# Layer-0 context attention scores: plain fp32 operands in place of the split q/k pairs, and a smaller q_x buffer

A Trainium2 kernel in raw Bass, reviewed for correctness before it was run.

## The reference

~~~python
import math
import jax, jax.numpy as jnp
from jax import lax
import numpy as np
D_MODEL = 2048
BATCH = 1
SEQ = 256
DEPTH = 2
GRID_W = 64
CTX_LEN = 256
D_MIX = D_MODEL
D_CONV = D_MIX // 4
D_ATTN = D_MIX // 2
D_POOL = D_MIX // 4
N_HEADS = 8
V_DIM = D_ATTN // N_HEADS
QK_DIM = V_DIM // 2
ATTN_SCALE = QK_DIM ** -0.5
Q_BLOCK = 128
CONV_W = 3
POOL_WINDOWS = (2, 4, 8, 16)
N_POOL_GROUPS = 4
POOL_GROUP = D_POOL // N_POOL_GROUPS
ROPE_THETA = 10000.0
LN_EPS = 1e-5
RMS_EPS = 1e-5
DEEPNORM_ALPHA = (2 * DEPTH) ** 0.25
DEEPNORM_BETA = (8 * DEPTH) ** -0.25
SPLIT_SIZES = (D_CONV, D_CONV, D_CONV, D_CONV, D_ATTN, D_ATTN, D_ATTN, D_ATTN, D_POOL, D_POOL)
SPLIT_POINTS = tuple(int(s) for s in np.cumsum(SPLIT_SIZES)[:-1])
D_IN = sum(SPLIT_SIZES)
ATT_K_OFF = 4 * D_CONV + D_ATTN
ATT_V_END = 4 * D_CONV + 3 * D_ATTN
def _layernorm(x, g, b):
    xf = x.astype(jnp.float32)
    mu = jnp.mean(xf, axis=-1, keepdims=True)
    var = jnp.mean(jnp.square(xf - mu), axis=-1, keepdims=True)
    return ((xf - mu) * lax.rsqrt(var + LN_EPS) * g + b).astype(x.dtype)
def _qk_heads(t):
    return t.reshape(t.shape[0], t.shape[1], N_HEADS, 2, QK_DIM)
def _v_heads(t):
    return t.reshape(t.shape[0], t.shape[1], N_HEADS, V_DIM)
def _rope_axial(x, rows, cols):
    half = QK_DIM // 2
    n = half // 2
    inv = ROPE_THETA ** (-jnp.arange(n, dtype=jnp.float32) / n)
    def rot(v, pos):
        ang = pos.astype(jnp.float32)[:, None] * inv
        cos = jnp.cos(ang)[None, :, None, None, :]
        sin = jnp.sin(ang)[None, :, None, None, :]
        v1, v2 = v[..., :n], v[..., n:]
        return jnp.concatenate([v1 * cos - v2 * sin, v1 * sin + v2 * cos], axis=-1)
    xf = x.astype(jnp.float32)
    return jnp.concatenate([rot(xf[..., :half], rows), rot(xf[..., half:], cols)], axis=-1).astype(x.dtype)
def _diff_attn(qb, k_all, v_all, lam):
    s = jnp.einsum('bqhid,bkhid->bhiqk', qb.astype(jnp.float32) * ATTN_SCALE, k_all.astype(jnp.float32))
    p = jax.nn.softmax(s, axis=-1)
    a = p[:, :, 0] - lam * p[:, :, 1]
    return jnp.einsum('bhqk,bkhe->bqhe', a.astype(v_all.dtype), v_all)
def _diff_subln(o, g, lam_init):
    of = o.astype(jnp.float32)
    y = of * lax.rsqrt(jnp.mean(jnp.square(of), axis=-1, keepdims=True) + RMS_EPS) * g * (1.0 - lam_init)
    return y.reshape(o.shape[0], o.shape[1], D_ATTN).astype(o.dtype)
def _short_conv(u, b_gate, c_gate, g, w):
    v = c_gate * u
    T = u.shape[1]
    vp = jnp.pad(v, ((0, 0), (1, 1), (0, 0)))
    y = vp[:, :T] * w[0] + vp[:, 1:T + 1] * w[1] + vp[:, 2:] * w[2]
    return jax.nn.silu(g) * (b_gate * y)
def _multiscale_pool(u, g, pool_w_l, pool_scale_l):
    B, T, _ = u.shape
    ug = u.reshape(B, T, N_POOL_GROUPS, POOL_GROUP).astype(jnp.float32)
    csum = jnp.concatenate([jnp.zeros_like(ug[:, :1]), jnp.cumsum(ug, axis=1)], axis=1)
    t = jnp.arange(T)
    diffs = []
    for gi, w in enumerate(POOL_WINDOWS):
        lo = jnp.clip(t - w // 2, 0, T)
        hi = jnp.clip(t + w - w // 2, 0, T)
        mean = (csum[:, hi, gi] - csum[:, lo, gi]) / (hi - lo).astype(jnp.float32)[None, :, None]
        diffs.append(mean - ug[:, :, gi])
    d = jnp.stack(diffs, axis=2).astype(u.dtype)
    y = jnp.einsum('btgc,gcd->btgd', d, pool_w_l).reshape(B, T, D_POOL) * pool_scale_l
    return jax.nn.silu(g) * y
def _mix_output(parts, att, lam_init, conv_w_l, subln_g_l, pool_w_l, pool_scale_l, w_out_l):
    cu, cb, cc, cg, _q, _k, _v, ag, pu, pg = parts
    y_conv = _short_conv(cu, cb, cc, cg, conv_w_l)
    y_attn = jax.nn.silu(ag) * _diff_subln(att, subln_g_l, lam_init)
    y_pool = _multiscale_pool(pu, pg, pool_w_l, pool_scale_l)
    return jnp.concatenate([y_conv, y_attn, y_pool], axis=-1) @ w_out_l
def first_inputs(seed: int = 0) -> dict:
    key = jax.random.key(seed)
    ks = jax.random.split(key, 18)
    f32 = jnp.float32
    def nrm(k, shape, s):
        return s * jax.random.normal(k, shape, f32)
    return {
        'x': nrm(ks[0], (BATCH, SEQ, D_MODEL), 1.0),
        'c': nrm(ks[1], (BATCH, D_MODEL), 1.0),
        'ctx': nrm(ks[2], (BATCH, CTX_LEN, D_MODEL), 1.0),
        'c_ctx': nrm(ks[3], (D_MODEL,), 1.0),
        'w_mod': nrm(ks[4], (DEPTH, D_MODEL, 3 * D_MODEL), 0.5 * D_MODEL ** -0.5),
        'b_mod': nrm(ks[5], (DEPTH, 3 * D_MODEL), 0.02),
        'w_in': nrm(ks[6], (DEPTH, D_MODEL, D_IN), D_MODEL ** -0.5),
        'conv_w': nrm(ks[7], (DEPTH, CONV_W, D_CONV), CONV_W ** -0.5),
        'lam_q1': nrm(ks[8], (DEPTH, QK_DIM), 0.1),
        'lam_k1': nrm(ks[9], (DEPTH, QK_DIM), 0.1),
        'lam_q2': nrm(ks[10], (DEPTH, QK_DIM), 0.1),
        'lam_k2': nrm(ks[11], (DEPTH, QK_DIM), 0.1),
        'subln_g': 1.0 + nrm(ks[12], (DEPTH, V_DIM), 0.02),
        'pool_w': nrm(ks[13], (DEPTH, N_POOL_GROUPS, POOL_GROUP, POOL_GROUP), POOL_GROUP ** -0.5),
        'pool_scale': 1.0 + nrm(ks[14], (DEPTH, D_POOL), 0.02),
        'w_out': nrm(ks[15], (DEPTH, D_MIX, D_MODEL), DEEPNORM_BETA * D_MIX ** -0.5),
        'ln_g': 1.0 + nrm(ks[16], (DEPTH, D_MODEL), 0.02),
        'ln_b': nrm(ks[17], (DEPTH, D_MODEL), 0.02),
    }
def first_block(x, c, ctx, c_ctx, w_mod, b_mod, w_in, conv_w, lam_q1, lam_k1, lam_q2, lam_k2,
              subln_g, pool_w, pool_scale, w_out, ln_g, ln_b):
    B, L, _ = x.shape
    ROWS = L // GRID_W
    rows = jnp.repeat(jnp.arange(ROWS, dtype=jnp.int32), GRID_W)
    cols = jnp.broadcast_to(jnp.arange(GRID_W, dtype=jnp.int32)[None, :], (ROWS, GRID_W)).reshape(-1)
    n_blk = L // Q_BLOCK
    xl, xc = x, ctx
    for l in range(DEPTH):
        last = l == DEPTH - 1
        sh_l, sc_l, g_l = jnp.split(jax.nn.silu(c) @ w_mod[l] + b_mod[l], 3, axis=-1)
        sh_c, sc_c, g_c = jnp.split(jax.nn.silu(c_ctx) @ w_mod[l] + b_mod[l], 3, axis=-1)
        hl = xl * (1.0 + sc_l[:, None, :]) + sh_l[:, None, :]
        hc = xc * (1.0 + sc_c) + sh_c
        lam_init = 0.8 - 0.6 * math.exp(-0.3 * l)
        lam = (jnp.exp(jnp.sum(lam_q1[l].astype(jnp.float32) * lam_k1[l].astype(jnp.float32)))
               - jnp.exp(jnp.sum(lam_q2[l].astype(jnp.float32) * lam_k2[l].astype(jnp.float32)))
               + lam_init)
        parts_l = jnp.split(hl @ w_in[l], SPLIT_POINTS, axis=-1)
        ql = _rope_axial(_qk_heads(parts_l[4]), rows, cols)
        kl = _rope_axial(_qk_heads(parts_l[5]), rows, cols)
        vl = _v_heads(parts_l[6])
        if last:
            kc, vc = jnp.split(hc @ w_in[l][:, ATT_K_OFF:ATT_V_END], 2, axis=-1)
            parts_c = None
        else:
            parts_c = jnp.split(hc @ w_in[l], SPLIT_POINTS, axis=-1)
            kc, vc = parts_c[5], parts_c[6]
        kc = _qk_heads(kc)
        vc = _v_heads(vc)
        k_all = jnp.concatenate([kc, kl], axis=1)
        v_all = jnp.concatenate([vc, vl], axis=1)
        q_blocks = ql.reshape(B, n_blk, Q_BLOCK, N_HEADS, 2, QK_DIM).swapaxes(0, 1)
        att_l = lax.map(lambda qb: _diff_attn(qb, k_all, v_all, lam), q_blocks)
        att_l = att_l.swapaxes(0, 1).reshape(B, L, N_HEADS, V_DIM)
        out_l = _mix_output(parts_l, att_l, lam_init, conv_w[l], subln_g[l], pool_w[l], pool_scale[l], w_out[l])
        xl_new = _layernorm(DEEPNORM_ALPHA * xl + g_l[:, None, :] * out_l, ln_g[l], ln_b[l])
        if not last:
            att_c = _diff_attn(_qk_heads(parts_c[4]), kc, vc, lam)
            out_c = _mix_output(parts_c, att_c, lam_init, conv_w[l], subln_g[l], pool_w[l], pool_scale[l], w_out[l])
            xc = _layernorm(DEEPNORM_ALPHA * xc + g_c * out_c, ln_g[l], ln_b[l])
        xl = xl_new
    return xl
DEPTH_2 = 1
HEAD_DIM = 128
N_HEADS_MOBA = D_MODEL // (2 * HEAD_DIM)
N_HEADS_FOX = D_MODEL // (2 * HEAD_DIM)
MOBA_WIDTH = N_HEADS_MOBA * HEAD_DIM
FOX_WIDTH = N_HEADS_FOX * HEAD_DIM
MOBA_BLOCK = 256
MOBA_TOPK = 3
MOBA_Q_CHUNK = 64
FOX_Q_BLOCK = 128
D_FF = 4 * D_MODEL
RMS_EPS_2 = 1e-6
IN_WIDTHS = (MOBA_WIDTH, MOBA_WIDTH, MOBA_WIDTH,
             FOX_WIDTH, FOX_WIDTH, FOX_WIDTH,
             N_HEADS_FOX,
             D_MODEL, D_MODEL)
D_IN_2 = sum(IN_WIDTHS)
def rms_norm(x, g):
    xf = x.astype(jnp.float32)
    y = xf * lax.rsqrt(jnp.mean(xf * xf, axis=-1, keepdims=True) + RMS_EPS_2)
    return (y * g.astype(jnp.float32)).astype(x.dtype)
def split_heads(t, n_heads):
    b, s, _ = t.shape
    return t.reshape(b, s, n_heads, HEAD_DIM).transpose(0, 2, 1, 3)
def merge_heads(t):
    b, h, s, d = t.shape
    return t.transpose(0, 2, 1, 3).reshape(b, s, h * d)
def to_chunks(a, c):
    a = a.reshape(a.shape[:2] + (a.shape[2] // c, c) + a.shape[3:])
    return jnp.moveaxis(a, 2, 0)
def from_chunks(a):
    a = jnp.moveaxis(a, 0, 2)
    return a.reshape(a.shape[:2] + (a.shape[2] * a.shape[3],) + a.shape[4:])
def alibi_slopes(n_heads):
    return jnp.exp2(-8.0 * jnp.arange(1, n_heads + 1, dtype=jnp.float32) / n_heads)
def moba_attention(q, k, v):
    b, h, s, d = q.shape
    s_pad = -(-s // MOBA_BLOCK) * MOBA_BLOCK
    pad = ((0, 0), (0, 0), (0, s_pad - s), (0, 0))
    q, k, v = jnp.pad(q, pad), jnp.pad(k, pad), jnp.pad(v, pad)
    nb = s_pad // MOBA_BLOCK
    n_sel = min(MOBA_TOPK, nb)
    scale = HEAD_DIM ** -0.5
    slopes = alibi_slopes(h)[None, :, None]
    kb = k.reshape(b, h, nb, MOBA_BLOCK, d)
    vb = v.reshape(b, h, nb, MOBA_BLOCK, d)
    kmean = jnp.mean(kb.astype(jnp.float32), axis=3)
    gate = jnp.einsum('bhtd,bhnd->bhtn', q.astype(jnp.float32), kmean)
    q_blk = jnp.arange(s_pad) // MOBA_BLOCK
    past = jnp.arange(nb)[None, :] < q_blk[:, None]
    gate = jnp.where(past, gate, -jnp.inf)
    top_vals, sel = lax.top_k(gate, n_sel)
    valid = jnp.isfinite(top_vals)
    bi = jnp.arange(b)[:, None, None, None]
    hi = jnp.arange(h)[None, :, None, None]
    blk_off = jnp.arange(MOBA_BLOCK)
    def chunk(args):
        ci, qc, selc, validc = args
        q_pos = ci * MOBA_Q_CHUNK + jnp.arange(MOBA_Q_CHUNK)
        own = (ci * MOBA_Q_CHUNK) // MOBA_BLOCK
        k_own = lax.dynamic_index_in_dim(kb, own, axis=2, keepdims=False)
        v_own = lax.dynamic_index_in_dim(vb, own, axis=2, keepdims=False)
        dist_own = (q_pos[:, None] - (own * MOBA_BLOCK + blk_off)[None, :])
        s_own = jnp.einsum('bhcd,bhsd->bhcs', qc, k_own).astype(jnp.float32) * scale
        s_own = s_own - slopes[..., None] * jnp.abs(dist_own).astype(jnp.float32)
        s_own = jnp.where(dist_own >= 0, s_own, -jnp.inf)
        k_sel = kb[bi, hi, selc]
        v_sel = vb[bi, hi, selc]
        s_sel = jnp.einsum('bhcd,bhcjsd->bhcjs', qc, k_sel).astype(jnp.float32) * scale
        sel_pos = selc[..., None] * MOBA_BLOCK + blk_off
        dist_sel = jnp.abs(q_pos[None, None, :, None, None] - sel_pos).astype(jnp.float32)
        s_sel = s_sel - slopes[..., None, None] * dist_sel
        s_sel = jnp.where(validc[..., None], s_sel, -jnp.inf)
        c, j = selc.shape[2], selc.shape[3]
        scores = jnp.concatenate([s_sel.reshape(b, h, c, j * MOBA_BLOCK), s_own], axis=-1)
        p = jax.nn.softmax(scores, axis=-1).astype(v.dtype)
        p_sel = p[..., :j * MOBA_BLOCK].reshape(b, h, c, j, MOBA_BLOCK)
        p_own = p[..., j * MOBA_BLOCK:]
        return (jnp.einsum('bhcjs,bhcjsd->bhcd', p_sel, v_sel)
                + jnp.einsum('bhcs,bhsd->bhcd', p_own, v_own))
    nc = s_pad // MOBA_Q_CHUNK
    out = lax.map(chunk, (jnp.arange(nc), to_chunks(q, MOBA_Q_CHUNK),
                          to_chunks(sel, MOBA_Q_CHUNK), to_chunks(valid, MOBA_Q_CHUNK)))
    return from_chunks(out)[:, :, :s]
def forgetting_attention(q, k, v, f_logit, b_forget):
    b, h, s, d = q.shape
    scale = HEAD_DIM ** -0.5
    log_f = jax.nn.log_sigmoid(f_logit.astype(jnp.float32) + b_forget.astype(jnp.float32))
    c = jnp.cumsum(log_f, axis=1).transpose(0, 2, 1)
    key_pos = jnp.arange(s)
    def chunk(args):
        ci, qc, cq = args
        sc = jnp.einsum('bhcd,bhsd->bhcs', qc, k).astype(jnp.float32) * scale
        sc = sc + cq[..., None] - c[:, :, None, :]
        q_pos = ci * FOX_Q_BLOCK + jnp.arange(FOX_Q_BLOCK)
        sc = jnp.where(q_pos[:, None] >= key_pos[None, :], sc, -jnp.inf)
        p = jax.nn.softmax(sc, axis=-1).astype(v.dtype)
        return jnp.einsum('bhcs,bhsd->bhcd', p, v)
    nc = s // FOX_Q_BLOCK
    cq = c.reshape(b, h, nc, FOX_Q_BLOCK).transpose(2, 0, 1, 3)
    out = lax.map(chunk, (jnp.arange(nc), to_chunks(q, FOX_Q_BLOCK), cq))
    return from_chunks(out)
def second_inputs(seed: int = 0) -> dict:
    key = jax.random.key(seed)
    ks = jax.random.split(key, 11)
    f32 = jnp.float32
    def normal(k, shape, scale):
        return jax.random.normal(k, shape, f32) * scale
    return {
        "x": normal(ks[0], (BATCH, SEQ, D_MODEL), 1.0),
        "norm_mix_g": 1.0 + normal(ks[1], (D_MODEL,), 0.02),
        "w_in": normal(ks[2], (D_MODEL, D_IN_2), D_MODEL ** -0.5),
        "b_forget": 2.0 + normal(ks[3], (N_HEADS_FOX,), 0.5),
        "w_proj_a": normal(ks[4], (MOBA_WIDTH, D_MODEL), MOBA_WIDTH ** -0.5),
        "w_proj_b": normal(ks[5], (FOX_WIDTH, D_MODEL), FOX_WIDTH ** -0.5),
        "w_out": normal(ks[6], (D_MODEL, D_MODEL), D_MODEL ** -0.5),
        "norm_mlp_g": 1.0 + normal(ks[7], (D_MODEL,), 0.02),
        "w_up": normal(ks[8], (D_MODEL, D_FF), D_MODEL ** -0.5),
        "w_down": normal(ks[9], (D_FF, D_MODEL), D_FF ** -0.5),
        "norm_final_g": 1.0 + normal(ks[10], (D_MODEL,), 0.02),
    }
def second_block(x, norm_mix_g, w_in, b_forget, w_proj_a, w_proj_b, w_out,
              norm_mlp_g, w_up, w_down, norm_final_g):
    split_idx = list(np.cumsum(IN_WIDTHS)[:-1])
    for _ in range(DEPTH_2):
        hn = rms_norm(x, norm_mix_g)
        z = hn @ w_in
        q_a, k_a, v_a, q_b, k_b, v_b, f_logit, g_a, g_b = jnp.split(z, split_idx, axis=-1)
        a = moba_attention(split_heads(q_a, N_HEADS_MOBA), split_heads(k_a, N_HEADS_MOBA),
                           split_heads(v_a, N_HEADS_MOBA))
        bfx = forgetting_attention(split_heads(q_b, N_HEADS_FOX), split_heads(k_b, N_HEADS_FOX),
                                   split_heads(v_b, N_HEADS_FOX), f_logit, b_forget)
        a = merge_heads(a) @ w_proj_a
        bfx = merge_heads(bfx) @ w_proj_b
        merged = jax.nn.sigmoid(g_a) * a + jax.nn.sigmoid(g_b) * bfx
        x = x + merged @ w_out
        hm = rms_norm(x, norm_mlp_g)
        x = x + jnp.square(jax.nn.relu(hm @ w_up)) @ w_down
    return rms_norm(x, norm_final_g)
def setup_inputs(seed=0):
    out = dict(first_inputs(seed))
    for name, value in second_inputs(seed + 1).items():
        if name != "x":
            out[name + "_2"] = value
    return out
def reference(
    x, c, ctx, c_ctx, w_mod, b_mod, w_in, conv_w, lam_q1, lam_k1, lam_q2, lam_k2, subln_g,
    pool_w, pool_scale, w_out, ln_g, ln_b, norm_mix_g_2, w_in_2, b_forget_2, w_proj_a_2,
    w_proj_b_2, w_out_2, norm_mlp_g_2, w_up_2, w_down_2, norm_final_g_2,
):
    x = first_block(
        x, c, ctx, c_ctx, w_mod, b_mod, w_in, conv_w, lam_q1, lam_k1, lam_q2, lam_k2, subln_g,
        pool_w, pool_scale, w_out, ln_g, ln_b,
    )
    return second_block(
        x, norm_mix_g_2, w_in_2, b_forget_2, w_proj_a_2, w_proj_b_2, w_out_2, norm_mlp_g_2,
        w_up_2, w_down_2, norm_final_g_2,
    )
_drawn_inputs = setup_inputs
def setup_inputs(seed=0):
    import zlib
    import numpy as np
    out = dict(_drawn_inputs(seed))
    spreads = {}
    factors = {'ctx': 2.933,
     'b_mod': 5.718,
     'lam_q1': 8.0,
     'lam_k1': 8.0,
     'lam_q2': 8.0,
     'lam_k2': 8.0,
     'subln_g': 8.0,
     'pool_scale': 8.0,
     'norm_mix_g_2': 5.645,
     'norm_mlp_g_2': 3.241,
     'norm_final_g_2': 2.764}
    for name, (base, spread) in spreads.items():
        noise = np.random.default_rng([zlib.crc32(name.encode()), seed]).standard_normal(out[name].shape)
        drawn = base * np.exp(spread * noise) if base else spread * noise
        out[name] = __import__('jax').numpy.asarray(drawn.astype(out[name].dtype))
    for name, factor in factors.items():
        out[name] = (out[name] * factor).astype(out[name].dtype)
    return out
~~~

## The kernel before

This version passed the check below.

Parts that the change does not touch are left out, as marked.

~~~python
import math
from contextlib import ExitStack
import numpy as np
import concourse.bass as bass
from concourse import mybir
F32 = mybir.dt.float32
F32R = mybir.dt.float32r
ALU = mybir.AluOpType
ACT = mybir.ActivationFunctionType
AX = mybir.AxisListType.X
P = 128
D = 2048
TOK = 256
WIDE = 2 * TOK
KT = D // P
LAYERS = 2
HEADS = 8
QK = 64
ALPHA = (2 * LAYERS) ** 0.25
LN_EPS = 1e-5
SUB_EPS = 1e-5
RMS_EPS = 1e-6
DIFF_SCALE = QK ** -0.5
HEAD_SCALE = P ** -0.5
WINDOWS = (2, 4, 8, 16)
LAM_INIT = [0.8 - 0.6 * math.exp(-0.3 * l) for l in range(LAYERS)]
MASKED = -1e30
UNIT = KT * P
HALF = UNIT // 2
SQUARE = 32
RAW_SLOTS = 4
SPLIT_SLOTS = 4
NMOD = 3 * D // P
MOD_GROUPS = LAYERS * NMOD // 4
MODS = 4 * MOD_GROUPS
SHARE = 4
TURNS = 19
GATED = 80
# ... lines 39 to 43 left out
W_PROJ = W_IN2 + 80
W_OUT2 = W_PROJ + 16
W_MLP = W_OUT2 + 16
WEIGHTS = W_MLP + 4 * 32 + 4
V_UNITS = [12, 8]
V_UNITS2 = 16
PAIRED = 12
PAIRS = 60
AHEAD = 78
PLACES = AHEAD + MODS
# ... lines 54 to 69 left out
IN_SLOTS = [("q", 0), ("k", 0), ("ag", 0), ("pu", 0), ("cu", 0), ("q", 1),
            ("k", 1), ("ag", 1), ("cc", 0), ("cg", 1), ("pg", 1), ("cb", 1)]
FIRST_SLOTS = {0: 0, 1: 1, 2: 2, 3: 3, 5: 4, 6: 5}
IN2_SLOTS = ["qa", "ka", "qb", "kb", "ga0", "ga1", "gb0", "gb1"]
VEC_COLS = {}
VEC_WIDTH = 0
# ... lines 76 to 81 left out
class InOrder:
    def __init__(self, engine, own):
        self.engine, self.own, self.base, self.count, self.last = engine, own, 0, 0, None
    def inc_own(self, instruction):
        instruction.then_inc(self.own, 1)
        self.count += 1
        self.last = (self.own, self.base + self.count)
    def inc(self, instruction, semaphore, value):
        instruction.then_inc(semaphore, 1)
# ... lines 91 to 93 left out
    def enter_loop(self, i, steps):
        self.outer = (self.base, self.count, steps)
        self.base, self.count = self.base + self.count + i * steps, 0
        self.last = (self.own, self.base)
    def leave_loop(self, turns):
        base, count, steps = self.outer
        assert self.count == steps, f"the body takes {self.count} steps, not {steps}"
        self.base, self.count = base, count + turns * steps
        self.last = (self.own, self.base + self.count)
class Unit:
    def __init__(self, first, i=0, per=0, j=0):
# ... lines 105 to 121 left out
        return self
    def early(self, n):
        return self.fixed is not None and self.fixed < n
def two_blocks(nc, stream, tokens, cond, vectors, lam_in, pool_w, w_forget, rope, squares, tables, final_gain, out):
    ctx = ExitStack()
    with ctx:
        at = [16512]
        def place(name, shape, dtype=F32, offset=None):
            here = at[0] if offset is None else offset
            if offset is None:
                at[0] += -(-4 * int(np.prod(shape)) // 32) * 32
                assert at[0] <= nc.sbuf_usable_end, (name, at[0] - nc.sbuf_usable_end)
            return nc.alloc_sbuf_tensor_at(name, [P, *shape], dtype, offset=here)
        def sem(name):
            return ctx.enter_context(nc.semaphore(name))
        raw = place("raw", [RAW_SLOTS, UNIT])
        w_hi = place("w_hi", [SPLIT_SLOTS, HALF], F32R)
        w_lo = place("w_lo", [SPLIT_SLOTS, HALF], F32R)
        x_at = at[0]
        x = place("x", [KT, 2, WIDE], F32R)
        xs = place("xs", [KT, 2, TOK], F32R, x_at)
        gates = place("gates", [2 * KT, TOK], F32, x_at + 4 * KT * WIDE)
        out2_x = place("out2_x", [2, KT, TOK], F32R, x_at + 4 * KT * WIDE)
        mlp_x = place("mlp_x", [KT, 2, TOK], F32R, x_at)
        hidden = place("hidden", [KT, 2, TOK], F32R, x_at + 4 * KT * WIDE)
        res = place("res", [KT, WIDE])
        z = place("z", [2, WIDE])
        q_at = at[0]
        q_t = place("q_t", [WIDE])
        k_t = place("k_t", [WIDE])
        q_x = place("q_x", [2, WIDE], F32R, q_at)
        v_last = place("v_last", [2, WIDE])
        gain_sb = place("gain_sb", [D], F32, q_at)
        wide_first = place("wide_first", [2, 2, WIDE], F32R, q_at)
        work_at = at[0]
        work = place("work", [6, WIDE])
        k_x = place("k_x", [2, WIDE], F32R, work_at + 16 * WIDE)
        proj_first = [place(f"proj_first{n}", [2, 2, TOK], F32R, here)
                      for n, here in enumerate((q_at + 4 * D // 2, work_at + 16 * WIDE, q_at))]
        a_t = place("a_t", [3, WIDE])
        se = place("se", [WIDE])
        shared_at = at[0]
        conv_in = place("conv_in", [2, TOK + 2])
        pad_a = place("pad_a", [2, TOK + 16])
        pad_b = place("pad_b", [2, TOK + 16])
        rope_sb = place("rope_sb", [2, TOK])
        shared_end = at[0]
        ident = place("ident", [P])
        mean_w = place("mean_w", [P])
        pool_sb = place("pool_sb", [P])
        vec = place("vec", [VEC_WIDTH])
        mod = place("mod", [LAYERS * NMOD, 2])
        cond_sb = place("cond_sb", [KT, 2])
        cond_e = place("cond_e", [KT, 2])
        cond_x = place("cond_x", [KT, SQUARE + 2 * (SHARE - 1)])
        chooser = place("chooser", [2 * SHARE])
        gate_ones = place("gate_ones", [SQUARE + 2 * (SHARE - 1)])
        tiny = place("tiny", [64])
        table_sb = place("table_sb", [5, TOK], F32, shared_at)
        wf_raw = place("wf_raw", [KT, HEADS], F32, shared_at + 5120)
        wf_hi = place("wf_hi", [KT, HEADS], F32R, shared_at + 5632)
# ... lines 183 to 229 left out
        LATE = [*range(13), 15, 14, 13]
        y_x = out2_x[:].rearrange("p a k t -> p k a t")
        PROJ_FIRST, WIDE_FIRST = 6, 2
# ... lines 233 to 252 left out
        banks = [ctx.enter_context(nc.psum_tensor(f"bank{n}", [P, WIDE], F32)) for n in range(8)]
# ... lines 254 to 354 left out
        TBANKS1 = t_banks(1, HEADS)
        def qk_count(l, h, kind):
            return 2 * (HEADS * l + h) + int(kind == "k") + 1
        W_IN = [W_IN0, W_IN1]
        SLOTS = len(IN_SLOTS)
# ... lines 360 to 482 left out
        def _(act):
# ... lines 484 to 510 left out
            def split(unit):
                round_half(unit, 0)
                round_half(unit, 1)
            def take_v(l, group, rows, used):
                act.wait_ge(half_used, used)
                for t in rows:
# ... lines 517 to 524 left out
            def values(l):
# ... lines 526 to 540 left out
                take_v(1, 1, range(4), 2 * first + 16)
            def slot(unit, gate=None, wide=True, after=None, last=False, gain=None, between=None, late=False, chain=None):
                if not (last or between and late):
                    round_half(unit.ahead(2), 0)
# ... lines 545 to 565 left out
            def round_even(k):
# ... lines 567 to 569 left out
                for s in range(2):
                    cols = slice(TOK * s, TOK * (s + 1))
                    last = act.activation(h_tmp[0][:, cols], res[:, k, cols], ACT.Identity,
                                          scale=mod[:, KT + k, s:s + 1], bias=mod[:, k, s:s + 1])
                own.inc_own(last)
                own.wait_own()
                act.activation(x[:, k, 0, :], h_tmp[0], ACT.Copy).then_inc(xhi_done, 1)
            act.wait_ge(cond_in, 16)
            act.activation(cond_e[:], cond_sb[:], ACT.Exp, scale=-1.0).then_inc(cond_exp, 1)
            for k in range(KT):
# ... lines 580 to 587 left out
                else:
                    act.wait_ge(h_odd, k // 2 + 1)
                    act.activation(x[:, k, 0, :], h_tmp[1], ACT.Copy).then_inc(xhi_done, 1)
            values(0)
            act.wait_ge(lam_sum, 1)
            for l in range(LAYERS):
                last = act.activation(tiny[:, 4 * l:4 * l + 2], tiny[:, 4 * l:4 * l + 2], ACT.Exp)
            last.then_inc(lam_exp, 1)
            def softmax(count, t_list):
                for n, t in enumerate(t_list):
                    act.wait_ge(top_done, count + n + 1)
                    for m in range(2):
                        last = act.activation(probs(t, m), scores(t, m), ACT.Exp, bias=top_s[:, 2 * t + m:2 * t + m + 1],
                                              scale=DIFF_SCALE, accum_out=sums[:, 2 * t + m:2 * t + m + 1])
                    own.inc(last, exp_done, count + n + 1)
            def scores(t, m):
                return att[2 * t + m][:, :] if t < 2 else att[4 + m][:, TOK * (t - 2):TOK * (t - 1)]
            def late_tile(k):
                act.activation(x_late[:, k, 0, :], res[:, LATE[k], TOK:WIDE], ACT.Copy).then_inc(xhi_done, 1)
            def last_tiles(unit):
                act.wait_ge(ot_used, 8 + 7)
# ... lines 609 to 615 left out
                late_tile(15)
            def layer_in(l):
                n_tiles = 4 if l == 0 else 2
                for unit, s, kind, p, half, wide in in_slots(l):
                    h = 2 * p + half
                    gate = {"ag": half, "cg": 2, "pg": 3}.get(kind)
                    if gate is not None:
                        gate = 16 * l + 4 * p + gate
                    early = l == 1 and kind in ("cg", "pg")
                    def chain():
                        if kind in ("cu", "cg"):
                            n = 3 if l == 0 else 2
                            head = 2 * p + int(kind == "cg")
                            for c in range(n):
                                act.wait_ge(t_done, t_banks(l, head) + c + 1)
                                own.inc(act.activation(a_t[:, c, :], att[c][:, :], ACT.Copy),
                                           at_full, t_banks(l, head) + c + 1)
                        elif s in (5, 10):
                            head = 2 * p + int(s == 10)
                            act.wait_ge(o_done, 8 * l + head + 1)
                            for t in range(n_tiles):
                                if t:
                                    own.wait_own()
                                squares = act.activation(junk, att[3][:, P * t:P * (t + 1)], ACT.Square,
                                                         accum_out=o_ss[:, t:t + 1])
                                if t < n_tiles - 1:
                                    own.inc_own(squares)
                            own.inc(squares, ss_full, 8 * l + head + 1)
                    def after():
                        if kind in ("q", "k"):
                            count, t = qk_count(l, h, kind), WIDE if wide else TOK
                            act.wait_ge(qk_ready, count)
                            own.inc(act.activation((q_x if kind == "q" else k_x)[:, 0, 0:t], z[:, unit.bank, 0:t], ACT.Copy),
                                       qk_rounded, count)
                        if l == 0 and kind == "ag" and (unit.fixed - PAIRED) % 16 == 14:
                            act.wait_ge(z_used, unit.taken + 1)
                            take_mod(KT + (unit.fixed - PAIRED) // 16, 1, 1)
                        if kind == "ag":
                            softmax(tiles(l, h), range(n_tiles))
                        elif not early:
                            chain()
                        if l == 0 and p == 3 and s in (8, 10):
                            y_tile(wide_tile(int(s == 10)), int(s == 10), slice(0, WIDE))
                        if l == 1 and p == 3 and 7 <= s <= 10:
                            if s == 7:
                                act.wait_ge(ot_used, 8 + 6)
                                act.wait_ge(z_used, unit.taken - 7)
                            for k in range(3 * s - 21, 3 * s - 18):
                                late_tile(k)
                    if l == 0 and (unit.fixed - PAIRED) % 16 == 15 and s != 3:
                        take_mod(KT + (unit.fixed - PAIRED) // 16, 1, 1)
                    def rest_of_operand():
                        if l == 1:
                            round_half(unit.ahead(2), 0)
                            last_tiles(unit)
                            return
                        act.wait_ge(lo_done, 2 * W_OUT0 + 1)
                        for k in range(WIDE_FIRST, KT):
                            if k == 13:
                                act.wait_ge(y_all, 1)
                            y_tile(wide_tile(k), k, slice(0, WIDE))
                        round_half(unit.ahead(2), 1)
                    slot(unit, gate=gate, wide=wide, after=after, chain=chain if early else None,
                         between=rest_of_operand if p == 3 and s == SLOTS - 1 else None, late=l == 1)
            def rough_rsqrt(t, eps, n, variance, ready, value):
# ... lines 681 to 709 left out
            def norm(l, t):
                square(l, KT - 1, 1)
                if l == 0:
                    act.wait_ge(gate_sum, 1)
                    act.wait_ge(z_used, taken_before(W_IN1))
                    own.inc(act.activation(z[:, 1, :], gemm_bank[0][:, :], ACT.Copy), modz_full, TURNS + 1)
                for k in range(KT):
                    act.wait_ge(scaled, 16 * l + k + 1)
                    if l == 0:
# ... lines 719 to 721 left out
                        for s in range(2):
                            cols = slice(TOK * s, TOK * (s + 1))
                            last = act.activation(h[:, cols], res[:, k, cols], ACT.Identity,
                                                  scale=mod[:, NMOD + KT + k, s:s + 1], bias=mod[:, NMOD + k, s:s + 1])
                        own.inc_own(last)
                        own.wait_own()
                        act.activation(x[:, k, 0, :], h, ACT.Copy).then_inc(xhi_done, 1)
                        if k == 7:
                            split(Unit(W_IN1 + 2))
                        if k == 12:
                            split(Unit(W_IN1 + 3))
                    else:
                        r = res[:, k, 0:TOK]
                        own.inc_own(act.activation(r, r, ACT.Identity, scale=vcol("ln_g", KT + k), bias=vcol("ln_b", KT + k)))
                        own.wait_own()
                        act.activation(xs[:, k, 0, :], r, ACT.Copy, scale=vcol("norm_mix_g", k)).then_inc(xhi_done, 1)
                        if k >= 4:
                            act.wait_ge(sq_used, k - 4 + 2)
# ... lines 740 to 742 left out
                if l == 1:
                    split(Unit(W_IN2 + 7))
            def y_tile(target, k, cols):
                act.activation(target[:, 0, 0:cols.stop - cols.start], res[:, k, cols], ACT.Copy).then_inc(xhi_done, 1)
            layer_in(0)
            layer_out(0)
# ... lines 749 to 754 left out
            act.wait_ge(table_in, 32)
            act.activation(wf_hi[:], wf_raw[:], ACT.Copy).then_inc(f_hi, 1)
            norm(1, TOK)
            rough_rsqrt(TOK, eps_rms, 2, att[1], sq_used, KT + 1)
# ... lines 759 to 779 left out
            def softmax2(p, kind):
                count = TILES1 + 2 * p + kind
                act.wait_ge(top_done, count + 1)
                for t in range(2):
                    keys = P * (t + 1)
# ... lines 785 to 812 left out
            with act.Fori(0, 4) as i:
                own.enter_loop(i, 0)
                for j in range(4):
# ... lines 816 to 823 left out
                    act.wait_ge(z_used, unit.taken + 1)
                    act.activation(out2_x[:, 0, 4 * i + j, :], res[:, 4 * i + j, TOK:WIDE], ACT.Copy).then_inc(xhi_done, 1)
                own.leave_loop(4)
            with act.Fori(0, 4) as i:
                own.enter_loop(i, 0)
                for j in range(4):
                    unit = Unit(W_OUT2, i, 4, j)
                    k = 4 * i + j
                    def after():
                        act.wait_ge(h_full, k + 1)
                        act.activation(mlp_x[:, k, 0, :], h_tmp[j % 2][:, 0:TOK], ACT.Copy).then_inc(xhi_done, 1)
                        square(2, k, j % 2, unit)
                    slot(unit, after=after)
                own.leave_loop(4)
            rough_rsqrt(TOK, eps_rms, 3, att[1], ms_done, 1)
            def up(first, c):
                with act.Fori(0, 4) as i:
                    own.enter_loop(i, 0)
                    for j in range(4):
                        unit = Unit(first, i, 4, j).taken_as(taken_before(W_MLP) + 16 * c + 4 * i + j)
                        k = 4 * i + j
                        def after():
                            act.wait_ge(h_full, 16 + 16 * c + k + 1)
                            act.activation(hidden[:, k, 0, :], h_tmp[0][:, 0:TOK], ACT.Copy).then_inc(xhi_done, 1)
                            if c == 0 and j % 2:
                                m = 2 * i + j // 2
# ... lines 850 to 893 left out
        def _(dve):
# ... lines 895 to 970 left out
            def modulation(turn, b, places):
# ... lines 972 to 979 left out
                own.inc(last, mod_done, turn + 1)
            def rest_tile(n, k, source, target, t):
                dve.wait_ge(xhi_done, 16 * n + k + 1)
                own.inc(dve.tensor_tensor(target[:, 1, 0:t], source, target[:, 0, 0:t].bitcast(F32),
                                             ALU.subtract), x_full, 16 * n + k + 1)
            def rest_x(n, k, source, target, t):
                rest_tile(n, k, source, target[:, k], t)
            def wide_rest(k):
# ... lines 988 to 996 left out
            for k in range(KT):
# ... lines 998 to 1000 left out
                if k % 2:
# ... lines 1002 to 1005 left out
                    for s in range(2):
                        cols = slice(TOK * s, TOK * (s + 1))
                        last = dve.tensor_scalar(h_tmp[1][:, cols], res[:, k, cols], mod[:, KT + k, s:s + 1],
                                                 mod[:, k, s:s + 1], ALU.mult, ALU.add)
                    own.inc(last, h_odd, k // 2 + 1)
# ... lines 1011 to 1026 left out
            for l in range(LAYERS):
                tt(tiny[:, 4 * l + 2:4 * l + 3], tiny[:, 4 * l + 1:4 * l + 2], tiny[:, 4 * l:4 * l + 1], ALU.subtract)
                own.wait_own()
                ts(tiny[:, 4 * l + 3:4 * l + 4], tiny[:, 4 * l + 2:4 * l + 3], -LAM_INIT[l], ALU.add)
# ... lines 1031 to 1035 left out
            def layer_in(l):
                n_tiles = 4 if l == 0 else 2
                ycols = slice(0, WIDE) if l == 0 else slice(TOK, WIDE)
                t_y = ycols.stop - ycols.start
                nseq = t_y // TOK
                def seq(ap):
                    return ap.rearrange("p (n t) -> p n t", t=TOK)
                for unit, s, kind, p, half, wide in in_slots(l):
                    h = 2 * p + half
                    gate = {"ag": half, "cg": 2, "pg": 3}.get(kind)
                    if gate is not None:
                        gate = 16 * l + 4 * p + gate
                    def silu(zz):
                        dve.wait_ge(se_full, gate + 1)
                        ts(se[:, 0:t_y], se[:, 0:t_y], 1.0, ALU.add)
                        own.wait_own()
                        own.inc_own(dve.reciprocal(se[:, 0:t_y], se[:, 0:t_y]))
                        own.wait_own()
                    def scale_output():
                        hh = 8 * l + 2 * p + int(s == 10)
                        dve.wait_ge(rs_full, hh + 1)
                        for t in range(n_tiles):
                            last = dve.tensor_scalar(o_sb[:, P * t:P * (t + 1)], att[3][:, P * t:P * (t + 1)],
                                                     o_rs[:, t:t + 1], None, ALU.mult)
                        own.inc(last, o_full, hh + 1)
                    def epilogue(zz):
                        if not wide:
                            ins = dve.tensor_tensor(zz[:, 0:TOK], zz[:, 0:TOK], zz[:, TOK:WIDE], ALU.add)
                            if gate is None:
                                own.inc_own(ins)
                            else:
                                own.inc(ins, z_sum, gate - 16 + 1)
                            own.wait_own()
                        zt = zz[:, 0:t_y]
                        if kind in ("q", "k"):
                            count, t = qk_count(l, h, kind), WIDE if wide else TOK
                            target = q_x if kind == "q" else k_x
                            own.inc_own(dve.stream_shuffle(se[:, 0:TOK], zz[:, 0:TOK],
                                                        [(n + 16) % 32 for n in range(32)]))
                            own.wait_own()
                            tt(zz[:, 0:TOK], zz[:, 0:TOK], rope_sb[:, 0, :], ALU.mult)
                            tt(se[:, 0:TOK], se[:, 0:TOK], rope_sb[:, 1, :], ALU.mult)
                            own.wait_own()
                            own.inc(dve.tensor_tensor(zz[:, 0:TOK], zz[:, 0:TOK], se[:, 0:TOK], ALU.add), qk_ready, count)
                            own.wait_own()
                            dve.wait_ge(qk_rounded, count)
                            return dve.tensor_tensor(target[:, 1, 0:t], zz[:, 0:t], target[:, 0, 0:t].bitcast(F32), ALU.subtract)
                        if kind == "ag":
                            silu(zt)
                            return stt_i(res[:, 4 * p + half, ycols], se[:, 0:t_y], vcol("subln_g", l), zt, ALU.mult, ALU.mult)
                        if kind == "cu":
                            return dve.tensor_copy(res[:, 4 * p + 2, ycols], zt)
                        y = res[:, 4 * p + 2, ycols]
                        if kind == "cc":
                            tt(conv_in[:, 0:nseq, 1:TOK + 1], seq(zt), seq(y), ALU.mult)
                            own.wait_own()
                            w = [vcol("conv_w", 12 * l + 4 * c + p) for c in range(3)]
                            ts(seq(y), conv_in[:, 0:nseq, 0:TOK], w[0], ALU.mult)
                            own.wait_own()
                            stt(seq(y), conv_in[:, 0:nseq, 1:TOK + 1], w[1], seq(y), ALU.mult, ALU.add)
                            own.wait_own()
                            return stt_i(seq(y), conv_in[:, 0:nseq, 2:TOK + 2], w[2], seq(y), ALU.mult, ALU.add)
                        if kind == "cb":
                            return dve.tensor_tensor(y, y, zt, ALU.mult)
                        if kind == "cg":
                            silu(zt)
                            tt(se[:, 0:t_y], se[:, 0:t_y], zt, ALU.mult)
                            own.wait_own()
                            return dve.tensor_tensor(y, y, se[:, 0:t_y], ALU.mult)
                        y = res[:, 4 * p + 3, ycols]
                        if kind == "pu":
                            return dve.tensor_copy(y, zt)
                        if l == 1:
                            scale_output()
                        silu(zt)
                        tt(se[:, 0:t_y], se[:, 0:t_y], zt, ALU.mult)
                        dve.wait_ge(pool_mm, 4 * l + p + 1)
# ... lines 1113 to 1172 left out
            def residual(l, k, b, loaded):
                def epilogue(zz):
                    if l == 0:
                        dve.wait_ge(xres_in[b], 16 * loaded)
# ... lines 1177 to 1225 left out
            def add(k):
                def epilogue(zz):
                    tt(zz[:, 0:TOK], zz[:, 0:TOK], zz[:, TOK:WIDE], ALU.add)
                    own.wait_own()
                    r = res[:, k, 0:TOK]
                    return dve.tensor_tensor(r, r, zz[:, 0:TOK], ALU.add)
                return epilogue
            def finish_rsqrt(t, eps, n, variance=att[1], target=rstd):
                dve.wait_ge(lnx_done, n - 1)
                tt(newton[:, 0:t], rstd[:, 0:t], rstd[:, 0:t], ALU.mult)
# ... lines 1236 to 1355 left out
            for p in range(HEADS):
                for s, kind in enumerate(IN2_SLOTS):
                    unit = Unit(W_IN2 + V_UNITS2 + SLOTS2 * p + s)
                    gate = 32 + 4 * p + s - 4 if s >= 4 else None
                    c = int(kind[1] == "b")
                    def epilogue(zz):
                        zt = zz[:, 0:TOK]
                        cols = slice(TOK * c, TOK * (c + 1))
# ... lines 1364 to 1396 left out
                    def after():
                        if kind in ("qb", "ga0"):
                            c = int(kind == "ga0")
                            count = TILES1 + 2 * p + c
                            dve.wait_ge(s_done, count + 1)
                            dve.wait_ge(o_done, HEADS1 + 2 * p)
                            for t in range(2):
# ... lines 1404 to 1432 left out
            with dve.Fori(0, 4) as i:
                own.enter_loop(i, STEPS["proj"])
                for j in range(4):
                    unit = Unit(W_PROJ, i, 4, j)
                    k = 4 * i + j
                    def epilogue(zz):
                        zb = z_b[:, j % 2, :]
                        tt(zz[:, 0:TOK], zz[:, 0:TOK], zz[:, TOK:WIDE], ALU.add)
# ... lines 1441 to 1486 left out
            for c in range(4):
                def up(unit, k):
                    def epilogue(zz):
                        tt(zz[:, 0:TOK], zz[:, 0:TOK], zz[:, TOK:WIDE], ALU.add)
                        own.wait_own()
# ... lines 1492 to 1564 left out
        def _(pe):
# ... lines 1566 to 1664 left out
            def mod_beside(n):
# ... lines 1666 to 1675 left out
                return None
            def stay_awake(bank, count):
                for n in range(count):
                    pe.matmul(bank[0:SQUARE, 0:TOK], cond_x[:, 0, 0:SQUARE], cond_rows[:, 0:TOK], start=True, stop=True)
            cond_rows = cond_x.rearrange("p k f -> p (k f)")
            def value_tile(k, group, rows_of):
# ... lines 1682 to 1686 left out
                for t in rows_of:
                    bank, rows = v_banks[0][group][t], slice(P * t, P * (t + 1))
                    pe.matmul(bank[:, :], x[:, k, 0, rows], hi, start=k == 0, stop=False)
                    pe.matmul(bank[:, :], x[:, k, 0, rows], lo, start=False, stop=False)
                    ins = pe.matmul(bank[:, :], x[:, k, 1, rows], hi, start=False, stop=k == KT - 1)
                if group == 1:
                    ins.then_inc(half_used, 1)
# ... lines 1694 to 1728 left out
                for kq in range(4):
                    unit = Unit(first + 4 + kq)
                    for g in range(2):
                        value_half(unit, g, 4 * kq + 2 * g, v_banks[l][1], 2 * l, x, ready)
            def turn_output(l, h):
                pe.wait_ge(o_full, 8 * l + h + 1)
                for t in range(4 if l == 0 else 2):
                    ins = pe.transpose(att[4][:, P * t:P * (t + 1)], o_sb[:, P * t:P * (t + 1)], ident[:])
                ins.then_inc(ot_done, 1)
            def layer_in(l):
                n_tiles = 4 if l == 0 else 2
                ycols = slice(0, WIDE) if l == 0 else slice(TOK, WIDE)
                values(l)
                for unit, s, kind, p, half, wide in in_slots(l):
                    halfway = mod_beside(unit.fixed) if l == 0 else None
                    product(unit, "wide" if wide else "narrow", 2 * l, x, halfway)
                    if kind == "ag":
                        h = 2 * p + half
                        pe.wait_ge(z_used, unit.taken)
                        pe.wait_ge(v_out, 8 * l + 8)
                        pe.wait_ge(ot_used, 8 * l + h)
                        maps = [slice(0, QK), slice(QK, P)]
                        for t in range(2):
                            mine = slice(P * t, P * (t + 1))
                            for n, (a, b) in enumerate(((0, 0), (0, 1), (1, 0))):
                                for m, rows in enumerate(maps):
                                    ins = pe.matmul(att[2 * t + m][:, :], q_x[rows, a, mine], k_x[rows, b, :],
                                                    start=n == 0, stop=n == 2)
                            ins.then_inc(s_done, 1)
                        for t in range(2, n_tiles):
                            mine, cols = slice(P * t, P * (t + 1)), slice(TOK * (t - 2), TOK * (t - 1))
                            for n, (a, b) in enumerate(((0, 0), (0, 1), (1, 0))):
                                for m, rows in enumerate(maps):
                                    ins = pe.matmul(att[4 + m][:, cols], q_x[rows, a, mine], k_x[rows, b, TOK:WIDE],
                                                    start=n == 0, stop=n == 2)
                            ins.then_inc(s_done, 1)
                    elif s in (4, 9):
                        h = 2 * p + int(s == 9)
                        for t in range(2):
                            pe.wait_ge(a_full, tiles(l, h) + t + 1)
                            for c in range(4):
                                ins = pe.transpose(att[t][:, P * c:P * (c + 1)], probs(t, 0)[:, P * c:P * (c + 1)],
                                                   ident[:])
                            ins.then_inc(t_done, 1)
                        if l == 0:
                            pe.wait_ge(a_full, tiles(l, h) + 4)
                            for t in range(2, 4):
                                for c in range(2):
                                    n = 2 * (t - 2) + c
                                    ins = pe.transpose(att[2][:, P * n:P * (n + 1)], probs(t, 0)[:, P * c:P * (c + 1)],
                                                       ident[:])
                            ins.then_inc(t_done, 1)
                        if s == 9:
                            pe.wait_ge(pool_w_in, 64 * l + 16 * p + 16)
                            pe.wait_ge(pool_d, 4 * l + p + 1)
                            pe.wait_ge(exp_done, tiles(l, h) + n_tiles)
                            pe.matmul(att[5][:, 0:ycols.stop - ycols.start], pool_sb[:, :],
                                      res[:, 4 * p + 3, ycols], start=True, stop=True).then_inc(pool_mm, 1)
                    elif s in (5, 10):
                        h = 2 * p + int(s == 10)
                        pe.wait_ge(at_full, t_banks(l, h) + (3 if l == 0 else 2))
                        for t in range(n_tiles):
                            o = att[3][:, P * t:P * (t + 1)]
                            n_keys = 4 if t < 2 else 2
                            for c in range(n_keys):
# ... lines 1794 to 1803 left out
            def mean_square(n):
                pe.wait_ge(csq_used, 16 * n + 16)
                pe.matmul(att[1][:, 0:TOK], mean_w[:], total_sq[:, 0:TOK], start=True, stop=True).then_inc(ms_done, 1)
            def pivot(l, t):
                pe.wait_ge(z_used, taken_before([W_OUT0, W_OUT1][l]) + 1)
                pe.matmul(att[0][:, 0:t], mean_w[:], res[:, 0, 0:t], start=True, stop=True).then_inc(pivot_done, 1)
            def means(l, t):
                pe.wait_ge(sum_full, l + 1)
                n = t // P
                def columns(bank, w, source):
                    for b in range(n):
                        ins = pe.matmul(bank[:, w * n + b:w * n + b + 1], source[:, P * b:P * (b + 1)], mean_w[:, 0:1],
                                        start=True, stop=True)
                    return ins
                pe.matmul(mean_at[l], mean_w[:], total[:, 0:t], start=True, stop=False)
                ins = columns(stats_at[l], 0, total)
                if l == 1:
# ... lines 1821 to 1825 left out
                columns(last_stats, 1, squared[1]).then_inc(mu_done, 1)
                pe.matmul(mean_at[l], mean_w[:], res[:, KT - 1, 0:t], start=False, stop=True).then_inc(mean_full, 1)
                if l == 0:
                    pe.wait_ge(gate_used, KT)
                    pe.wait_ge(z_full, Unit(W_OUT0 + 14).taken + 1)
                    for g in range(SHARE):
                        window = slice(2 * (SHARE - 1 - g), 2 * (SHARE - 1 - g) + SQUARE)
                        ins = pe.matmul(gemm_bank[0][SQUARE * g:SQUARE * (g + 1), :], gate_ones[:, window], gate_acc[g],
                                        start=True, stop=True)
                    ins.then_inc(gate_sum, 1)
                else:
                    stay_awake(att[5], 2)
                for b in range(n):
                    pe.wait_ge(spread_in, 4 * l + b + 1)
                    ins = pe.matmul(rstd_at[:, P * b:P * (b + 1)], mean_w[:], rstd[:, P * b:P * (b + 1)], start=True, stop=True)
                ins.then_inc(rstd_full, 1)
                if l == 0:
# ... lines 1843 to 1882 left out
            for p in range(HEADS):
                for s, kind in enumerate(IN2_SLOTS):
# ... lines 1885 to 1924 left out
                    elif kind in ("ga1", "gb1"):
# ... lines 1926 to 1931 left out
                        pe.matmul(att[3][:, P:2 * P], second, a_t[:, c, 2 * P:3 * P],
                                  start=False, stop=True).then_inc(o_done, 1)
            plain(W_PROJ, 4, "pair", 5, proj_tile)
            plain(W_OUT2, 4, "narrow", 6, y_x)
# ... lines 1936 to 1994 left out
STEPS = {"proj": 16, "out2": 4, "down": 0, "up": 8}
# ... lines 1996 to 2073 left out
def kernel(**inputs):
# ... lines 2075 to 2098 left out
    args = [nc.dram_tensor(k, v.shape, mybir.dt.from_np(v.dtype), kind="ExternalInput").ap()
            for k, v in arrays.items()]
    out = nc.dram_tensor("out", (P, 2, D), F32, kind="ExternalOutput").ap()
# ... lines 2102 to 2106 left out
~~~

## The change

In the first block's first layer, context queries attend only to context keys. The change keeps plain fp32 copies of the context halves of q and k, and computes those scores with one fp32 matmul per map instead of three F32R products of rounded and remainder parts. The rounded/remainder pair for q then covers only the 256 latent tokens, and the freed half of its space holds the two context copies. ScalarE makes each context copy while VectorE is still applying the rotary embedding to the latent half.

~~~diff
--- before.py
+++ after.py
@@ -148,9 +148,10 @@
         z = place("z", [2, WIDE])
         q_at = at[0]
         q_t = place("q_t", [WIDE])
         k_t = place("k_t", [WIDE])
-        q_x = place("q_x", [2, WIDE], F32R, q_at)
+        q_x = place("q_x", [2, TOK], F32R, q_at)
+        context_q, context_k = (place(f"context_{n}", [TOK], F32, q_at + 8 * TOK + 4 * TOK * i) for i, n in enumerate("qk"))
         v_last = place("v_last", [2, WIDE])
         gain_sb = place("gain_sb", [D], F32, q_at)
         wide_first = place("wide_first", [2, 2, WIDE], F32R, q_at)
         work_at = at[0]
@@ -642,11 +643,14 @@
                                     own.inc_own(squares)
                             own.inc(squares, ss_full, 8 * l + head + 1)
                     def after():
                         if kind in ("q", "k"):
-                            count, t = qk_count(l, h, kind), WIDE if wide else TOK
+                            count = qk_count(l, h, kind)
+                            rounded = q_x[:, 0, :] if kind == "q" else k_x[:, 0, :]
+                            if l == 0:
+                                act.activation((context_q if kind == "q" else context_k)[:], z[:, unit.bank, TOK:WIDE], ACT.Copy)
                             act.wait_ge(qk_ready, count)
-                            own.inc(act.activation((q_x if kind == "q" else k_x)[:, 0, 0:t], z[:, unit.bank, 0:t], ACT.Copy),
+                            own.inc(act.activation(rounded, z[:, unit.bank, 0:TOK if kind == "q" else WIDE], ACT.Copy),
                                        qk_rounded, count)
                         if l == 0 and kind == "ag" and (unit.fixed - PAIRED) % 16 == 14:
                             act.wait_ge(z_used, unit.taken + 1)
                             take_mod(KT + (unit.fixed - PAIRED) // 16, 1, 1)
@@ -1067,10 +1071,10 @@
                                 own.inc(ins, z_sum, gate - 16 + 1)
                             own.wait_own()
                         zt = zz[:, 0:t_y]
                         if kind in ("q", "k"):
-                            count, t = qk_count(l, h, kind), WIDE if wide else TOK
-                            target = q_x if kind == "q" else k_x
+                            count = qk_count(l, h, kind)
+                            target, cols = (q_x, slice(0, TOK)) if kind == "q" else (k_x, slice(0, WIDE))
                             own.inc_own(dve.stream_shuffle(se[:, 0:TOK], zz[:, 0:TOK],
                                                         [(n + 16) % 32 for n in range(32)]))
                             own.wait_own()
                             tt(zz[:, 0:TOK], zz[:, 0:TOK], rope_sb[:, 0, :], ALU.mult)
@@ -1078,9 +1082,9 @@
                             own.wait_own()
                             own.inc(dve.tensor_tensor(zz[:, 0:TOK], zz[:, 0:TOK], se[:, 0:TOK], ALU.add), qk_ready, count)
                             own.wait_own()
                             dve.wait_ge(qk_rounded, count)
-                            return dve.tensor_tensor(target[:, 1, 0:t], zz[:, 0:t], target[:, 0, 0:t].bitcast(F32), ALU.subtract)
+                            return dve.tensor_tensor(target[:, 1, :], zz[:, cols], target[:, 0, :].bitcast(F32), ALU.subtract)
                         if kind == "ag":
                             silu(zt)
                             return stt_i(res[:, 4 * p + half, ycols], se[:, 0:t_y], vcol("subln_g", l), zt, ALU.mult, ALU.mult)
                         if kind == "cu":
@@ -1755,13 +1759,12 @@
                                     ins = pe.matmul(att[2 * t + m][:, :], q_x[rows, a, mine], k_x[rows, b, :],
                                                     start=n == 0, stop=n == 2)
                             ins.then_inc(s_done, 1)
                         for t in range(2, n_tiles):
-                            mine, cols = slice(P * t, P * (t + 1)), slice(TOK * (t - 2), TOK * (t - 1))
-                            for n, (a, b) in enumerate(((0, 0), (0, 1), (1, 0))):
-                                for m, rows in enumerate(maps):
-                                    ins = pe.matmul(att[4 + m][:, cols], q_x[rows, a, mine], k_x[rows, b, TOK:WIDE],
-                                                    start=n == 0, stop=n == 2)
+                            mine = slice(P * (t - 2), P * (t - 1))
+                            for m, rows in enumerate(maps):
+                                ins = pe.matmul(att[4 + m][:, TOK * (t - 2):TOK * (t - 1)], context_q[rows, mine],
+                                                context_k[rows, :], start=True, stop=True)
                             ins.then_inc(s_done, 1)
                     elif s in (4, 9):
                         h = 2 * p + int(s == 9)
                         for t in range(2):
~~~

## The check

The check is the build for the chip, then a run in the instruction-level simulator with its race detector on. The run must end, and the outputs must be finite and agree with the reference within bounds. The ways it can end:

A. it passes
B. a data race: two accesses to the same memory (SBUF, PSUM or DRAM) that nothing orders, a PSUM bank conflict among them
C. a semaphore race: a wait that different increments can meet, or an increment or clear that is not ordered with a wait and can change what the wait sees
D. deadlock or hang: instructions wait on each other for ever, whether the build finds the cycle, the simulator stops, or the run times out
E. NaN or inf turns up in an output or on the way
F. wrong values: finite, but they differ from the reference by more than the check allows
G. a read of memory that was never written or still holds another tile's data, or an access out of bounds
H. the build refuses the kernel: no space, an operand or instruction that the hardware rules do not allow, or a check of the builder such as low-precision accumulation
I. the chip stops the program with an error

## The review, before the run

**Space.** The old `q_x` took 2·512·4 = 4096 bytes at `q_at`. The new one takes 2048. `context_q` covers +2048 to +3072 and `context_k` covers +3072 to +4096. They do not overlap each other, and they stop where `v_last` begins. `wide_first[0]` and `gain_sb` alias the region as before.

**Shapes and layout.** Latent tokens are columns 0:TOK and context tokens are TOK:WIDE, because rope touches only `zz[:, 0:TOK]`.
- For q, both the rounding copy and the remainder use 256 columns.
- For k, both use 512. In layer 1 the old score matmul already read all of `k_x`, so k was wide there too.
- `mine = slice(P * (t - 2), P * (t - 1))` maps t = 2, 3 to columns 0:128 and 128:256. This is correct.

**PE read of the context copies.** The ag slot waits `pe.wait_ge(z_used, unit.taken)`. VectorE finishes the k unit only after `dve.wait_ge(qk_rounded, count)`. ScalarE raises that semaphore with the rounding copy, which it issues after the context copy. This is ordered.

**Overwriting for the next head.** `softmax` makes ScalarE wait on `top_done` for all four tiles, and those waits come after `s_done`. PE's reads are therefore over before the next q slot. The `wide_first` writes at p = 3, s = 8 and s = 10 come after the same waits.

**z reuse.** The context copy reads z ahead of the rounding copy. VectorE's `z_used` follows `qk_rounded`, so a later overwrite of z is ordered. VectorE changes only columns 0:TOK of z, so it does not touch what the context copy reads.

**PSUM.** Map 0 uses rows 0:64 into `att[4]` and map 1 uses rows 64:128 into `att[5]`, so each bank serves one row tile. The Trainium skill's PSUM page says a starting matmul clears the bank's written bits and leaves the data. Starting t = 3 therefore keeps t = 2's finished columns. `s_done` still rises once per tile.

**Semaphore counts.** No increment was added or removed. `qk_ready` and `qk_rounded` each still get one per q or k unit.

**Numerics.** A full fp32 product is at least as good as the three-part split. Context q and k take no rope, and columns TOK:WIDE are copied unrotated.

**Least trusted place.** The new first ScalarE instruction in `after()` is:

`act.activation((context_q if kind == "q" else context_k)[:], z[:, unit.bank, TOK:WIDE], ACT.Copy)`

It stands before `act.wait_ge(qk_ready, count)`. ScalarE itself appears to evacuate the GEMM bank into z, as `norm` does with `act.activation(z[:, 1, :], gemm_bank[0][:, :], ACT.Copy)`. So this is a ScalarE read of bytes that ScalarE has just written.

In the old version the chain was evacuation, `z_full`, VectorE, `qk_ready`, then the ScalarE read. The `qk_ready` wait was thus also the completion wait for the evacuation. The new copy runs ahead of it, and neither `own.wait_own()` nor a wait on `z_full` is visible.

Program order is not treated as enough elsewhere in this kernel. `own.inc_own(last)` and `own.wait_own()` stand between the `h_tmp[0]` write and its ScalarE read. The `junk` loop waits even for a repeated write. The Trainium skill's VectorE page likewise reports stale same-engine reads when no semaphore intervenes.

The body of `slot` is partly hidden. A `round_half` of a later weight may run between evacuation and `after()`, but its natural waits are on weight arrival and slot release, which do not show that z has landed. q and k units carry no gate, so a wait inside the gate path would not cover them. Only a wait that covers the evacuation, or an explicit drain, reached by q and k units in the hidden lines would close this.

The first exposure is the first layer-0 q unit, with k and every later head the same.

**Build.** fp32 matmuls already exist here, and K = 64 at partition 64 was already used with F32R. The risk is small.

A 0.33, B 0.56, C 0.01, D 0.01, E 0.01, F 0.03, G 0.02, H 0.02, I 0.01

Forecast: B

## The result

The version failed with a data race.

~~~text
RaceCondition: Single-core race (core 0)
READ(z_59) without proper synchronization with prior op WRITE(z_59) which is Activation instruction #96, but this READ is only synchronized with Activation instructions through #90.
Prior Instruction I-1017 : ACT Activation wait:S[half_used]>=26 out=[dt.float32@z_59_set:[[1024, 128], [1, 512]]] in=[dt.float32@bank0_set:[[512, 128], [1, 512]], 0, 1, 0] func=ActivationFunctionType.Copy  update:S[z_full]++1
Current Instruction I-1020 : ACT Activation out=[dt.float32@context_q_63_set:[[256, 128], [1, 256]]] in=[dt.float32@z_59_set+256:[[1024, 128], [1, 256]], 0, 1, 0] func=ActivationFunctionType.Copy 
~~~

## The repair

A later version passed the same check. Against the failing version:

~~~diff
--- before.py
+++ after.py
@@ -640,21 +640,21 @@
                                 squares = act.activation(junk, att[3][:, P * t:P * (t + 1)], ACT.Square,
                                                          accum_out=o_ss[:, t:t + 1])
                                 if t < n_tiles - 1:
                                     own.inc_own(squares)
                             own.inc(squares, ss_full, 8 * l + head + 1)
                     def after():
                         if kind in ("q", "k"):
                             count = qk_count(l, h, kind)
                             rounded = q_x[:, 0, :] if kind == "q" else k_x[:, 0, :]
+                            act.wait_ge(qk_ready, count)
                             if l == 0:
                                 act.activation((context_q if kind == "q" else context_k)[:], z[:, unit.bank, TOK:WIDE], ACT.Copy)
-                            act.wait_ge(qk_ready, count)
                             own.inc(act.activation(rounded, z[:, unit.bank, 0:TOK if kind == "q" else WIDE], ACT.Copy),
                                        qk_rounded, count)
                         if l == 0 and kind == "ag" and (unit.fixed - PAIRED) % 16 == 14:
                             act.wait_ge(z_used, unit.taken + 1)
                             take_mod(KT + (unit.fixed - PAIRED) // 16, 1, 1)
                         if kind == "ag":
                             softmax(tiles(l, h), range(n_tiles))
                         elif not early:
                             chain()
~~~

## Why

**The two instructions.** The prior instruction is a ScalarE Copy from `bank0` into `z_59`. It writes 512 columns from offset 0 and updates `S[z_full]++`. `z` is `place("z", [2, WIDE])`, so a partition row is 1024 elements and this write is `z[:, 0, 0:WIDE]`: ScalarE emptying a GEMM bank.

The current instruction is a ScalarE Copy into `context_q`, reading `z_59_set+256` for 256 columns. That is `z[:, 0, TOK:WIDE]`, the upper half of what was just written. It comes from the line the change added in `after()`:

`act.activation((context_q if kind == "q" else context_k)[:], z[:, unit.bank, TOK:WIDE], ACT.Copy)`

The printed instruction carries no wait.

**How the message comes about.** The write is Activation instruction #96. At the read, ScalarE is known to have finished its own instructions only through #90. Nothing between the two told ScalarE that #96 was complete, and the checker does not count issue order between these two ScalarE instructions as completion. Which wait established #90 is not shown.

**Why the earlier version passed.** There `act.wait_ge(qk_ready, count)` stood directly before the only read of z in this branch, and that read covered the same columns for a wide unit. The wait looked like one for the rotated latent half, but it did a second job. VectorE raises `qk_ready` after working on the evacuated z. So the chain ran evacuation, `z_full`, VectorE, `qk_ready`, ScalarE, and it came back to ScalarE with proof that the evacuation had landed.

The VectorE wait on `z_full` is not among the printed lines. The passing runs imply that such an edge exists.

The new copy needs no rotated data, since rope changes only `zz[:, 0:TOK]`. It was therefore placed ahead of that wait. It still needed the evacuated data, and it lost the only edge that covered it.

**Which trip.** The target is `context_q`, so this is a layer-0 q unit. The writer's wait is `half_used>=26`, and 26 = 2 · 13. At two halves per unit that fits unit 12, the first after the 12 that `V_UNITS` gives layer 0 and so the first q slot, if `half_used` rises once per half from unit 0. The k unit takes the same path and would have the same gap. The run stopped before showing that.

**The repair.** It moves one line: `act.wait_ge(qk_ready, count)` now stands above the `if l == 0:` copy. The context copy then sits behind the same edge as the rounding copy. This is a cure, because the wait is met only after VectorE has worked on the latent columns of z, which requires the evacuation, one instruction for all 512 columns, to be complete.

No count changes, and nothing else is in the diff. The smaller `q_x`, the placement of `context_q` and `context_k`, the fp32 score matmuls and the VectorE slices all stay as they were in the passing version, so none of them was at fault.

The price is overlap: the context copy no longer runs beside the rope arithmetic. A direct ScalarE wait on the evacuation's `z_full` count, placed before the copy, should also close the gap and keep the overlap. That is not run.

## On a chip

Possibly. The Trainium skill's VectorE page reports measured stale reads between consecutive same-engine instructions with no semaphore, a ScalarE accumulator output among them, and stale context columns here would give wrong layer-0 context scores. The same page says one intervening VectorE op removes its case, and what ran on ScalarE between I-1017 and I-1020 is not shown, so harm at this exact spot is not settled.

## The review in hindsight

The review was right in letter and cause. The deciding step was to ask what the old `act.wait_ge(qk_ready, count)` had been proving. It answered: "The `qk_ready` wait was thus also the completion wait for the evacuation. The new copy runs ahead of it".

It inferred that ScalarE writes z from the similar copy in `norm`. The tool confirmed this: the prior instruction is an ACT Copy from `bank0` that updates `z_full`. The review then showed from `own.inc_own(last)` and `own.wait_own()` around `h_tmp[0]` that this kernel does not rely on issue order for a same-engine read after a write. It also set aside the weight-rounding waits in `slot` as proving nothing about z.

Its prediction of the first layer-0 q unit fits the `context_q` target and the wait `half_used>=26`.

The places it cleared (the PE reads, reuse for the next head, the column starts in `att[4]` and `att[5]`, the placement) were unchanged in the repaired version, which passed. No real flaw shows. The 0.33 kept for a pass covered a possible wait in the hidden body of `slot`, and the run showed that no wait covering the evacuation took effect there.

## What to carry to other kernels

When an instruction is moved or added ahead of a wait, list everything that wait was ordering, not only the value it is named for. A round trip through another engine can be the only proof that an engine's own earlier write has landed. If the new instruction reads data the same engine wrote, find the semaphore that covers that write; issue order did not satisfy the race detector here.
